# A change to a kernel

A Trainium2 kernel in Tile. Each change is traced through the code before it is run; then its result is given, and at the end why.

## The inputs

From the reference program:

~~~python
D_MODEL = 1024
BATCH = 1
SEQ = 512
DEPTH = 1
N_META = 16
CHUNK = 64
EPS = 1e-6
M_HEADS = 4
M_DV = D_MODEL // M_HEADS
M_DQK = M_DV // 2
M_QK = M_HEADS * M_DQK
M_V = M_HEADS * M_DV
CONV_W = 4
F_BIAS = 3.0
G_HEADS = 4
G_DV = D_MODEL // G_HEADS
G_DK = G_DV // 2
G_QK = G_HEADS * G_DK
G_V = G_HEADS * G_DV
G_RANK = 16
G_TAU = 16.0
D_FF = ((8 * D_MODEL + 3 * 256 - 1) // (3 * 256)) * 256
PROJ_WIDTHS = (M_QK, M_QK, M_V, M_HEADS, M_HEADS, M_V, G_QK, G_QK, G_V, G_RANK, G_V, D_MODEL, D_MODEL)
N_PROJ = sum(PROJ_WIDTHS)
kernel_name = 'hybrid_mlstm_gla_block'
_drawn_inputs = setup_inputs
def setup_inputs(seed: int = 0) -> dict:
    key = jax.random.key(seed)
    ks = jax.random.split(key, 24)
    f32 = jnp.float32
    nrm = lambda k, shape, s: jax.random.normal(k, shape, f32) * s
    m_gate_b = jnp.stack([nrm(ks[6], (DEPTH, M_HEADS), 0.01),
                          F_BIAS + nrm(ks[7], (DEPTH, M_HEADS), 0.1)], axis=1)
    return {
        'x': nrm(ks[0], (BATCH, SEQ, D_MODEL), 1.0),
        'meta_tokens': nrm(ks[1], (N_META, D_MODEL), 1.0),
        'norm1_g': 1.0 + nrm(ks[2], (DEPTH, D_MODEL), 0.02),
        'w_in': nrm(ks[3], (DEPTH, D_MODEL, N_PROJ), D_MODEL ** -0.5),
        'conv_w': nrm(ks[4], (DEPTH, CONV_W, 2 * M_QK), CONV_W ** -0.5),
        'conv_b': nrm(ks[5], (DEPTH, 2 * M_QK), 0.01),
        'm_gate_b': m_gate_b,
        'g_a2': nrm(ks[8], (DEPTH, G_RANK, G_QK), G_RANK ** -0.5),
        'g_a2_b': nrm(ks[9], (DEPTH, G_QK), 0.01),
        'm_head_g': 1.0 + nrm(ks[10], (DEPTH, M_HEADS, M_DV), 0.02),
        'g_head_g': 1.0 + nrm(ks[11], (DEPTH, G_HEADS, G_DV), 0.02),
        'w_branch_m': nrm(ks[12], (DEPTH, M_V, D_MODEL), M_V ** -0.5),
        'w_branch_g': nrm(ks[13], (DEPTH, G_V, D_MODEL), G_V ** -0.5),
        'w_out': nrm(ks[14], (DEPTH, D_MODEL, D_MODEL), D_MODEL ** -0.5),
        'norm2_g': 1.0 + nrm(ks[15], (DEPTH, D_MODEL), 0.02),
        'w_ff_gate': nrm(ks[16], (DEPTH, D_MODEL, D_FF), D_MODEL ** -0.5),
        'w_ff_up': nrm(ks[17], (DEPTH, D_MODEL, D_FF), D_MODEL ** -0.5),
        'w_ff_down': nrm(ks[18], (DEPTH, D_FF, D_MODEL), D_FF ** -0.5),
        'final_g': 1.0 + nrm(ks[19], (D_MODEL,), 0.02),
    }
def setup_inputs(seed=0):
    import zlib
    import numpy as np
    out = dict(_drawn_inputs(seed))
    spreads = {}
    factors = {'norm1_g': 3.193,
     'conv_b': 64.0,
     'g_a2_b': 39.11,
     'm_head_g': 64.0,
     'g_head_g': 40.166,
     'norm2_g': 11.451,
     'final_g': 22.794}
    for name, (base, spread) in spreads.items():
        noise = np.random.default_rng([zlib.crc32(name.encode()), seed]).standard_normal(out[name].shape)
        drawn = base * np.exp(spread * noise) if base else spread * noise
        out[name] = __import__('jax').numpy.asarray(drawn.astype(out[name].dtype))
    for name, factor in factors.items():
        out[name] = (out[name] * factor).astype(out[name].dtype)
    return out
~~~

## The kernel

This version passes the check below. Parts that the changes do not touch are left out, as marked.

~~~python
import math
from contextlib import ExitStack
import concourse.bass as bass
import concourse.tile as tile
from concourse import mybir
from concourse._compat import with_exitstack
F32 = mybir.dt.float32
F32R = mybir.dt.float32r
I32 = mybir.dt.int32
AF = mybir.ActivationFunctionType
ALU = mybir.AluOpType
PSUM = bass.MemoryType.PSUM
P = 128
D = 1024
KT = 8
NM = 16
NS = 512
NT = NM + NS
HALF = NT // 2
H = 4
DFF = 2816
FT = DFF // P
# ... lines 23 to 28 left out
C_N1, C_N2, C_FG = 0, 8, 16
# ... lines 30 to 35 left out
NPAR = C_ID + 128
K_MADD, K_M01, K_SEL = 0, 512, 1024
NCON = K_SEL + 8
# ... lines 39 to 41 left out
HA = NT - 256
# ... lines 43 to 45 left out
def job_list():
    one = lambda *a: [(x,) for x in a]
# ... lines 48 to 51 left out
    two = lambda n, i: [((n, 2 * i), (n, 2 * i + 1))]
# ... lines 53 to 55 left out
    o += two("gm", 0) + two("gm", 1) + g(0) + two("gm", 2) + two("gm", 3)
    for i in range(4):
        o += bm(i)
    q, v, r = ([g(h)[i] for h in range(H)] for i in range(3))
    o += [q[1], v[1], q[2], r[1], v[2], q[3], v[3], r[2], r[3]]
    for i in range(4):
        o += two("gg", i)
    o += one(*(("bg", m) for m in bgs))
    for i in range(4):
# ... lines 65 to 73 stand in the diff
DN0 = UNITS.index(("down", 0))
# ... lines 75 to 81 stand in the diff
    return (CH * c, CH * c + CH) if c < NCK - 1 else (NT - CH, NT)
# ... lines 83 to 89 stand in the diff
    cnt = [0]
    def nm(s):
        cnt[0] += 1
        return f"{s}_{cnt[0]}"
    cpool = ctx.enter_context(tc.tile_pool(name="cpool", bufs=1))
    wpool = ctx.enter_context(tc.tile_pool(name="wpool", bufs=3))
    tpool = ctx.enter_context(tc.tile_pool(name="tpool", bufs=NTT))
    psum = ctx.enter_context(tc.tile_pool(name="psum", bufs=8, space=PSUM))
    def tt(dt=F32, n=NT, p=P):
        t = tpool.tile([P, TW], dt, tag="t", name=nm("t"))
        return t[:p, :n]
    def bank():
        return psum.tile([P, 512], F32, tag="b", name=nm("b"))
    table = [None]
    def act(o, i, func, **kw):
        want = TABLE.get(func)
        if want is not None and table[0] not in want:
            table[0] = want[0]
            if func != AF.Silu:
                S.preload_act_table_set(want[0])
        S.activation(o, i, func, **kw)
    class Box:
# ... lines 112 to 118 stand in the diff
            return
        w = next(e[0], 0)
        if w == 0:
            q.remove(e)
        else:
            e[1] = w - 1
# ... lines 125 to 132 stand in the diff
        mixers.append([gen, 0])
    def drain():
        while side or mixers:
            tick()
    raws, splits = {}, {}
    job_ix, unit_ix, item_ix, n_raw, n_mix = [0], [0], [0], [0], [0]
    ready = [0]
    lr = lambda t, j: t[:, j * NS:(j + 1) * NS]
    mixw = {}
    def load_raw(u):
# ... lines 143 to 158 stand in the diff
        splits[u] = [whi(raws[u])]
    def split_lo(u):
        splits[u].append(wlo(raws.pop(u), splits[u][0]))
    def fetch_mix():
        if n_mix[0] < len(MIXED):
            u = MIXED[n_mix[0]]
            n_mix[0] += 1
            st = mixw[u] = Box()
            st.w = {}
            st.f = wpool.tile([P, D], F32, tag="wf", name=nm("wf"), bufs=2)
            nc.sync.dma_start(lr(st.f, 1), lr(wst[u + 1], 0))
            G.dma_start(lr(st.f, 1), lr(wst[u + 1], 1), accum_op=ALU.add)
# ... lines 171 to 173 left out
    def e_hi(u):
        mixw[u].eh = whi(raws[u + 1])
    def e_lo(u):
        st = mixw[u]
        two_parts(st, st.eh, wlo(raws[u + 1], st.eh), "p7", "p4")
    def s2(u):
        b = raws.pop(u + 1)
        V.tensor_tensor(lr(mixw[u].f, 0), lr(b, 0), lr(b, 1), ALU.add)
    def a_hi(u):
        mixw[u].ah = whi(raws[u])
    def a_lo(u):
        st = mixw[u]
        two_parts(st, st.ah, wlo(raws[u], st.ah), "q1", "p2")
    def s4(u):
        st = mixw[u]
        st.g = wpool.tile([P, NS], F32, tag="wg", name=nm("wg"), bufs=1)
        V.tensor_tensor(st.g, lr(st.f, 0), lr(raws.pop(u), 1), ALU.add)
    def f_hi(u):
        mixw[u].fh = whi(mixw[u].f)
    def f_lo(u):
        st = mixw[u]
        two_parts(st, st.fh, wlo(st.f, st.fh), "q6", "q5")
        st.f = None
        fetch_mix()
    def g_hi(u):
        st = mixw[u]
        st.gh = wpool.tile([P, NS], F32R, tag="wgh", name=nm("wgh"), bufs=1)
        S.copy(st.gh, st.g)
    def g_lo(u):
        st = mixw[u]
        t = wpool.tile([P, NS], F32R, tag="wgl", name=nm("wgl"), bufs=1)
        V.tensor_tensor(t, st.g, st.gh.bitcast(F32), ALU.subtract)
        st.g = None
        st.w["p3"] = st.gh, t
    PLAIN = {"s": [(split_hi, 2), (split_lo, 4)], "e": [(e_hi, 1), (e_lo, 3), (s2, 4)],
             "a": [(a_hi, 1), (a_lo, 3), (f_hi, 4), (s4, 5)]}
    EARLY = [(a_hi, 0), (a_lo, 1), (f_hi, 1), (s4, 2), (f_lo, 2)]
    FIRST = {"s": [(split_hi, ("p3", 0)), (split_lo, ("p3", 3))],
             "e": [(e_hi, ("p3", 0)), (e_lo, ("p3", 3)), (s2, ("q6", 2))]}
    SECOND = {"s": [(split_hi, ("p2", 0)), (split_lo, ("p2", 2))],
              "a": [(a_hi, ("p2", 0)), (a_lo, ("p2", 2)), (f_hi, ("q5", 0)), (s4, ("q5", 2))],
              "e": [(e_hi, ("p2", 0)), (e_lo, ("p2", 2)), (s2, ("q5", 2))]}
    def begin(*names, more=True):
        u, j = unit_ix[0], job_ix[0]
        assert JOBS[j] == names, (JOBS[j], names)
        unit_ix[0] += len(names)
        job_ix[0] += 1
# ... lines 221 to 226 stand in the diff
        n = item_ix[0] + 2
        if all(i[0] == "s" for i in ITEMS[n - 2:n + 1]) and len(names) == 1 and more:
            n += 1
        while tables and ready[0] < min(n, len(ITEMS)):
            kind, v = ITEMS[ready[0]]
            ready[0] += 1
            for f, at in tables.pop(0)[kind]:
                steps.setdefault(at, []).append(lambda f=f, v=v: f(v))
        return u, steps
    pend = {}
    def left(*names):
        for n in names:
            if n in pend:
                pend.pop(n)()
    def mm3(o, w, k, ah, al, c0, c1, first, last):
        w_h = w[0][:, k * P:(k + 1) * P]
        w_l = w[1][:, k * P:(k + 1) * P]
        T.matmul(o, w_h, ah[:, c0:c1], start=first, stop=False)
        T.matmul(o, w_h, al[:, c0:c1], start=False, stop=False)
        T.matmul(o, w_l, ah[:, c0:c1], start=False, stop=last)
    PENDING = {0: ["s5"], 1: ["mid", "c22"], 2: ["p3"], 3: ["c12"], 5: ["fin"]}
    def unit(name, outs, ah, al, extra=None):
        u, steps = begin(name)
        for k, fs in (extra or {}).items():
            steps[k // 2] = fs + steps.get(k // 2, [])
        if extra:
            steps = {k + 2 if k > 1 else k: v for k, v in steps.items()}
        w = splits.pop(u)
        for k in range(KT):
            for o, c0, c1 in outs:
                mm3(o, w, k, ah[k], al[k], c0, c1, k == 0, k == KT - 1)
            left(*PENDING.get(k, ()))
            for f in steps.get(k, ()):
                f()
            tick()
    def unit_all(name, banks=None, extra=None):
        ps = [b[:, :HALF] for b in banks or (bank(), bank())]
        scale = X.scale
        unit(name, [(ps[a], a * HALF, (a + 1) * HALF) for a in range(2)], X.h, X.l, extra)
        return ps, scale
    def unit_real(name, ah=None, al=None):
        o = bank()
        if ah is None:
# ... lines 270 to 274 left out
    SEVEN = ("q1", "q5", "q6", "p2", "p3", "p4", "p7")
    def seven(o, w, x, n, start, hook, c0, c1, ks=range(4)):
        wh, wl = w[n]
        xh_, xl_ = x[n]
        for k in ks:
            h, l = wh[:, k * P:(k + 1) * P], wl[:, k * P:(k + 1) * P]
            T.matmul(o, h, xh_[k][:, c0:c1], start=start and k == 0, stop=False, skip_group_check=not start)
            T.matmul(o, h, xl_[k][:, c0:c1], start=False, stop=False, skip_group_check=not start)
            T.matmul(o, l, xh_[k][:, c0:c1], start=False, stop=k == 3, skip_group_check=not start)
            hook(n, k)
    def pair(names, x, cols, sink, last_k=False):
        u, steps = begin(*names)
        w = mixw[u].w
        bz, bx, by = (bank()[:, :cols[1] - cols[0]] for _ in range(3))
        e = sink(bz, bx, by)
        todo = {("p7", 0): ["s5"], ("p7", 2): ["mid", "c22"], ("q6", 0): ["c12"], ("q6", 2): ["fin"]}
        mine = {("p3", 0): ["s1", "s7"], ("p4", 0): ["s2"], ("p2", 1): ["c21"], ("q5", 0): ["c11"]}
        if not last_k:
            steps.setdefault(("p7", 3), []).append(lambda: f_lo(u))
        else:
            steps.setdefault(("p2", 3), []).extend(steps.pop(("q6", 2), []))
        steps.setdefault(("q6", 1), []).append(lambda: g_hi(u))
        steps.setdefault(("p4", 1), []).append(lambda: g_lo(u))
        def hook(n, k):
            left(*todo.get((n, k), ()))
            for s in mine.get((n, k), ()):
                e.pop(s)()
            for f in steps.get((n, k), ()):
                f()
            if k % 2:
                tick()
        quiet = lambda n, k: None
        if last_k:
            for b, n in ((bx, "q1"), (bz, "p7"), (by, "p2")):
# ... lines 309 to 338 left out
    def sink_of(boxes, a_all, b_all, func=None):
        def sink(bz, bx, by):
# ... lines 341 to 347 left out
            def fin():
# ... lines 349 to 352 left out
            return dict(
# ... lines 354 to 358 left out
                c12=lambda: S.copy(a[:, m(a_all):], bx[:, h2]),
# ... lines 360 to 364 left out
    pr = cpool.tile([P, NPAR], F32, name="pr")
    ones = cpool.tile([P, P], F32, name="ones")
# ... lines 367 to 372 left out
    for v in range(2):
        raws[v] = wpool.tile([P, D], F32, tag="raw", name=nm("raw"), bufs=4)
# ... lines 375 to 397 left out
    def open_hpool():
        mpool_stack.close()
        hpool.append(apool_stack.enter_context(tc.tile_pool(name="hpool", bufs=6)))
# ... lines 401 to 419 left out
    w2 = [[wpool.tile([P, D], F32R, tag=t, name=nm(t), bufs=4) for t in ("whi", "wlo")] for _ in range(2)]
    def halves(v, j):
        hi, lo = w2[v]
        S.copy(lr(hi, j), lr(raws[v], j))
        V.tensor_tensor(lr(lo, j), lr(raws[v], j), lr(hi, j).bitcast(F32), ALU.subtract)
    for k in range(KT):
# ... lines 426 to 428 left out
        hi = tt(F32R)
        act(hi, xs[k], AF.Copy, scale=g)
        lo = tt(F32R)
# ... lines 432 to 435 left out
        splits[v] = w2[v]
# ... lines 437 to 443 left out
        for o, c0, c1 in ss:
            act(y0[:, c0:c1], o, AF.Ln, bias=b_eps, scale=1.0 / n)
        act(y0, y0, AF.Exp, scale=-0.5)
        V.tensor_tensor(t, y0, y0, ALU.mult)
        for o, c0, c1 in ss:
# ... lines 449 to 465 left out
        act(y, y, AF.Exp, scale=-0.5)
# ... lines 467 to 484 left out
    def normed_x():
        nh, nl = [], []
        for k in range(KT):
# ... lines 488 to 490 left out
            hi, lo = tt(F32R), tt(F32R)
# ... lines 492 to 501 left out
        X.h, X.l, X.scale = nh, nl, None
    def mixed_x(i):
# ... lines 504 to 506 left out
        c1, c2 = slice(0, HA), slice(256, NT)
# ... lines 508 to 516 left out
        def two(n, src, neg=False):
            hi, lo = tt(F32R, 2 * HA), tt(F32R, 2 * HA)
# ... lines 519 to 531 left out
        plus = lambda t, m, c: G.dma_start(three(t), mem(m, c), accum_op=ALU.add)
# ... lines 533 to 561 left out
        i, scale = ps
# ... lines 563 to 571 left out
        box.v = t
# ... lines 573 to 579 left out
        box.v = t
# ... lines 581 to 583 left out
        for i, scale in pss:
# ... lines 585 to 595 left out
    def gate_rows(ps):
# ... lines 597 to 612 left out
        act(r1, r1, AF.Exp, scale=-1.0)
# ... lines 614 to 648 left out
        rows = [a0]
        n_ix = 0
        for d in range(NCK):
            if d > 0:
                nxt = tt(p=32)
# ... lines 654 to 674 left out
    def conv(box, ps, m, isk):
# ... lines 676 to 681 left out
        c0 = 0 if isk else NM
# ... lines 683 to 689 left out
        box.v = a
    def conv_act(q, k, src):
# ... lines 692 to 700 left out
        for b, a in ((q, src[0].v), (k, src[1].v)):
            n = a.shape[1]
            hi, lo = tt(F32R, n), tt(F32R, n)
# ... lines 704 to 707 left out
        src[0].v = src[1].v = None
    def values(box, tail, vf, h, need_lo):
# ... lines 710 to 744 left out
        at = {r[:2]: i * P for i, r in enumerate(rest)}
        def pick(j):
            def f(c, vt):
                if (c, vt) in at:
                    return ta[:, at[c, vt]:at[c, vt] + P]
                return full[vt][j][:, c * P:(c + 1) * P]
            return f
        vf[0].v = vf[1].v = None
        box.v = pick(0), pick(1)
# ... lines 754 to 780 left out
        T.matmul(ss, onesr, sh, start=True, stop=False)
        T.matmul(ss, onesr, sl, start=False, stop=True)
# ... lines 783 to 789 left out
        act(y0, x, AF.Ln, scale=1.0 / 256.0)
        yield 1
        act(y0, y0, AF.Exp, scale=-0.5)
# ... lines 793 to 808 left out
    def part(y, k, j):
# ... lines 810 to 813 left out
        else:
            s, hi = y[k]
            lo = tt(F32R, NS)
# ... lines 817 to 833 left out
    def mlstm(h, q, k, v, gates, dst):
# ... lines 835 to 858 left out
        for i in range(NCK + 1):
            cur = None
            if i < NCK:
# ... lines 862 to 876 left out
                cur = sp, e, WOFF[i], n
# ... lines 878 to 938 left out
    def gla_decay(h, gq, gk, dk):
# ... lines 940 to 946 left out
        ps = [bank()[:, :HALF], bank()[:, :HALF]]
# ... lines 948 to 958 left out
        act(l, l, AF.Exp, scale=-1.0)
# ... lines 960 to 968 left out
        V.tensor_tensor(v4(b3), v4(bc), v4(bc)[:, :, mid - NM:mid - NM + 1].to_broadcast([P, 4, CH]), ALU.subtract)
        V.tensor_scalar(b3[:, :NM], bc[:, :NM], bc[:, NM // 2 - 1:NM // 2], None, op0=ALU.subtract)
        ex = apool.tile([P, 3, 4], F32, tag="ex", name=nm("ex"), bufs=2)
# ... lines 972 to 975 left out
        act(e2, b3, AF.Exp, scale=1.0 / TAU)
# ... lines 977 to 979 left out
        while gq.v is None or gk.v is None:
# ... lines 981 to 987 left out
    def gla(h, dk, v, gates, dst):
        while dk.v is None:
# ... lines 990 to 992 left out
        pk = bank()
# ... lines 994 to 998 left out
        S.copy(kit, pk)
        ap_ = bank()
        blk = lambda c: slice(CH * c, CH * c + CH)
# ... lines 1002 to 1006 left out
        while v.v is None:
# ... lines 1008 to 1010 left out
        Us = [bank(), bank()]
# ... lines 1012 to 1021 left out
        for c in range(4):
            U = Us[c // 2][:, 256 * (c % 2):256 * (c % 2) + 256]
            Sn = apool.tile([P, 256], F32, tag="S", name=nm("S"), bufs=2)
            act(Sn, U, AF.Copy, scale=ex[:, 2, c:c + 1])
# ... lines 1026 to 1028 left out
            Sp = apool.tile([P, 256], F32, tag="Sp", name=nm("Sp"), bufs=4)
            V.tensor_scalar(Sp, Sv, ex[:, 1, c:c + 1], None, op0=ALU.mult)
            Sps.append(Sp)
            yield 2
        yield 2
        o = [bank(), bank()]
        for c in range(4):
            for vt in range(2):
                T.matmul(o[vt][:, blk(c)], gv(c, vt), att[:, blk(c)], start=True, stop=False)
                T.matmul(o[vt][:, blk(c)], Sps[c][:, vt * P:(vt + 1) * P], qd[:, blk(c)], start=False, stop=True)
            yield 1
        yield 1
        run(head_out(o, None, C_GG, gates, h, dst))
    def box():
        b = Box()
        b.v = None
# ... lines 1045 to 1050 stand in the diff
    def opening():
        for i in range(24):
            T.matmul(ps_g[0][:, :P], onesr, onesr, start=True, stop=True)
        begin(("gates", 0), more=False)
        steps = begin(("mq", 0), more=False)[1]
        for k in range(KT):
            for v, ps in enumerate((ps_g, ps_q)):
                for a in range(2):
                    mm3(ps[a][:, :HALF], splits[v], k, xh[k], xl[k], a * HALF, (a + 1) * HALF, k == 0, k == KT - 1)
        for v in range(2):
            splits.pop(v)
        return steps
    late = opening()
    nc.sync.dma_start(pr[:, C_A2:C_ID], par[:, C_A2:C_ID])
    nc.sync.dma_start(cn[:, :NS], con[:, K_MADD:K_MADD + NS])
    nc.sync.dma_start(cn[:, NS:], con[:, K_SEL:])
    X.scale = rstd
    ps_q = [p[:, :HALF] for p in ps_q]
    run(row_norm())
    L2, R2 = slice(0, 256), slice(256, NS)
    def put(names, hi, lo):
        for j, n in enumerate(names):
            mg[n][0].append(hi[:, j * 256:(j + 1) * 256])
            mg[n][1].append(lo[:, j * 256:(j + 1) * 256])
    def lower(o, src, hi):
        V.scalar_tensor_tensor(o, src, 0.5, hi.bitcast(F32), ALU.mult, ALU.subtract)
    def upper_mix(k):
        b = mo[k].v
        c = tt(n=NS)
        V.tensor_tensor(c[:, L2], b[:, L2], b[:, R2], ALU.subtract)
        mo[k].c = c
        (q, q_), (f, f_) = ((t[:, L2], t[:, R2]) for t in (tt(F32R, NS), tt(F32R, NS)))
        act(q, b[:, L2], AF.Copy, scale=0.5)
        yield 1
        act(f, c[:, L2], AF.Copy, scale=0.5)
        lower(q_, b[:, L2], q)
        put(("q1",), q, q_)
        yield 1
        lower(f_, c[:, L2], f)
        put(("q5",), f, f_)
    def lower_mix(k):
        b, b1, c = mo[k + 4].v, mo[k].v, mo[k].c
        h = tt(F32R, NS)
        act(h, b, AF.Copy, scale=0.5)
        t = c[:, R2]
        V.tensor_tensor(t, b[:, R2], b1[:, R2], ALU.subtract)
        d = tt(n=NS)
        V.scalar_tensor_tensor(d[:, L2], c[:, L2], -1.0, b[:, R2], ALU.mult, ALU.subtract)
        p = tt(F32R, NS)
        p, p_ = p[:, L2], p[:, R2]
        act(p, t, AF.Copy, scale=0.5)
        l = tt(F32R, NS)
        lower(l, b, h)
        put(("p2", "p3"), h, l)
        V.scalar_tensor_tensor(d[:, R2], d[:, L2], -1.0, b[:, L2], ALU.mult, ALU.subtract)
        yield 1
        dh, dl = tt(F32R, NS), tt(F32R, NS)
        act(dh, d, AF.Copy, scale=0.5)
        lower(p_, t, p)
        put(("p7",), p, p_)
        yield 1
        lower(dl, d, dh)
        put(("q6", "p4"), dh, dl)
        mo[k].v = mo[k + 4].v = mo[k].c = None
    def branch(box, ps, sg, add=None, then=None):
        t = sg.v
        V.scalar_tensor_tensor(t, t, 1.0, ps, ALU.add, ALU.mult)
        if add is not None:
            V.tensor_tensor(t, t, add.v, ALU.add)
            add.v = None
        box.v = t
        sg.v = None
        if then is not None:
            yield from then
# ... lines 1125 to 1127 left out
    merged = [box() for _ in range(8)]
    gm, gg = [box() for _ in range(8)], [box() for _ in range(8)]
    mg = {n: ([], []) for n in SEVEN}
    mo = [box() for _ in range(8)]
# ... lines 1132 to 1151 left out
    held = {}
    def hold(what, i, boxes, func):
        held[what] = held.get(what, []) + [unit_real((what, i))]
        if i == 0:
            run(gates_of(boxes[:1], held.pop(what), func))
        elif i == 1:
            run(gates_of(boxes[1:], held.pop(what), func))
        elif i % 2:
            run(gates_of(boxes, held.pop(what), func))
    def joined(y, k, j):
        while y[k] is None:
            tick()
        if not isinstance(y[k], tuple):
            part(y, k, 0)
        if j and len(y[k]) == 2:
            part(y, k, 1)
    def first_two(names, y):
        (u, s0), (v, s1) = begin(names[0], more=False), begin(names[1], more=False)
        w = splits.pop(u), splits.pop(v)
        os = bank(), bank()
        for k in range(KT):
            for j in (k, k + 1, k + 2):
                if j < KT and (j == k or y[j] is not None):
                    joined(y, j, j < k + 2)
            for o, ws in zip(os, w):
                mm3(o, ws, k, y[k][0], y[k][1], 0, NS, k == 0, k == KT - 1)
            for q in (2 * k, 2 * k + 1):
                left(*PENDING.get(q, ()))
                for f in (s0, s1)[q // 8].get(q % 8, ()):
                    f()
                tick()
        return os
# ... lines 1184 to 1193 left out
    for job in JOBS[2:]:
# ... lines 1195 to 1197 left out
        if len(job) == 2:
            if what == "gm" and i == 0:
                while X.ready < 2:
                    tick()
# ... lines 1202 to 1207 left out
            elif what == "gv":
                pair(job, X.w, ALL, sink_of(b.vf, True, True))
            elif what == "gr":
                pair(job, X.w, REAL, sink_of(b.gates, False, False, AF.Silu))
            else:
                if what == "gg" and i == 6:
                    run(some_parts(yg, 2))
                elif what == "gm" and i == 4:
                    run(some_parts(ym, 4))
                pair(job, X.w, REAL, sink_of({"gm": gm, "gg": gg}[what][i:i + 2], False, False, AF.Tanh))
        elif what == "mq":
            b = head("m", i)
            b.src = [box(), box()]
            run(conv(b.src[0], unit_all(job[0]), i, False))
        elif what == "mk":
            b = head("m", i)
            if i == 0:
                b.src = [box(), box()]
                run(conv(b.src[0], (ps_q, rstd), 0, False))
                run(gate_rows(([p[:, :HALF] for p in ps_g], rstd)))
            run(conv(b.src[1], unit_all(job[0], *((ps_k, late) if i == 0 else ())), 4 + i, True))
            run(conv_act(b.q, b.k, b.src))
        elif what == "mv":
            run(evac_all(head("m", i // 2).vf[i % 2], unit_all(job[0])))
            if i == 4:
                run(mixed_x(0))
                run(mixed_x(1))
            elif i == 1:
                run(normed_x())
            elif i == 2:
                fetch_mix()
                fetch_mix()
# ... lines 1240 to 1245 stand in the diff
        elif what == "bg":
            if i == 3:
                load_x(0)
            run(branch(mo[i], branch_unit(job[0], yg), gg[i], merged[i],
                       upper_mix(i) if i < 4 else lower_mix(i - 4)))
    del ym, yg, xh, xl, gts
    X.w = X.h = X.l = None
    apool_stack.close()
    fpool = ctx.enter_context(tc.tile_pool(name="fpool", bufs=2))
    def ft(dt=F32):
        return fpool.tile([P, NS], dt, tag="f", name=nm("f"), bufs=8)
    hres, hf = [], ([], [])
    acc = []
    def add_square(m, src):
        sq = tt(n=NS)
        act(sq, src, AF.Square)
        yield 1
        if m < 2 or m == 6:
            acc.append(sq)
        elif m < 6:
            G.dma_start(acc[m % 2], sq, accum_op=ALU.add)
        else:
            V.tensor_tensor(sq, sq, acc.pop(), ALU.add)
            V.tensor_tensor(acc[0], acc[0], acc.pop(), ALU.add)
            V.tensor_tensor(acc[0], acc[0], sq, ALU.add)
    def residual(m, t):
        hres.append(t)
        g = pr[:, C_N2 + m:C_N2 + m + 1]
        a, b = tt(F32R, NS), tt(F32R, NS)
        act(a, t, AF.Copy, scale=g)
        V.scalar_tensor_tensor(b, t, g, a.bitcast(F32), ALU.mult, ALU.subtract)
        hf[0].append(a)
        hf[1].append(b)
        yield 2
        yield from add_square(m, t)
    def sink_out(m):
        def sink(bz, bx, by):
            lo, hi = slice(0, 256), slice(256, NS)
            a, b, s, r = ft(), ft(), tt(n=NS), tt(n=NS)
            xa, xb = xres.pop(m), xres.pop(m + 1)
            load_x(m + 2)
            minus = lambda o, x, y: V.scalar_tensor_tensor(o, x, -1.0, y, ALU.mult, ALU.subtract)
            def fin():
                run(residual(m, a))
                run(residual(m + 1, b))
            return dict(
                s1=lambda: V.tensor_tensor(s[:, lo], bx, xa[:, lo], ALU.add),
                s7=lambda: S.copy(s[:, hi], bz),
                s2=lambda: V.tensor_tensor(r[:, lo], bx, xb[:, lo], ALU.subtract),
                s5=lambda: V.tensor_tensor(r[:, hi], bx, xb[:, hi], ALU.subtract),
                c21=lambda: minus(b[:, lo], bz, r[:, lo]),
                c11=lambda: V.tensor_tensor(a[:, lo], by, s[:, lo], ALU.add),
                c22=lambda: minus(b[:, hi], s[:, hi], r[:, hi]),
                c12=lambda: V.tensor_tensor(a[:, hi], bx, xa[:, hi], ALU.add), fin=fin)
# ... lines 1300 to 1302 left out
    while len(hf[1]) < 6:
        tick()
    rs2 = box()
    def norm2():
        yield 1
        sh, sl = tt(F32R, NS), tt(F32R, NS)
        S.copy(sh, acc[0])
        V.tensor_tensor(sl, acc[0], sh.bitcast(F32), ALU.subtract)
        yield 3
        ps = bank()
        T.matmul(ps, onesr, sh, start=True, stop=False)
        T.matmul(ps, onesr, sl, start=False, stop=True)
        yield 3
        rs2.v = rsqrt_mean([(ps, 0, NS)], float(D), NS)
        acc.clear()
    ff = [None] * FT
    def swiglu(m, og, ou):
        while rs2.v is None:
# ... lines 1321 to 1327 left out
        G.tensor_tensor(t2, t1, t2, ALU.mult)
        ff[m] = t2
    HS = NS // 2
    xw = {}
    hx = [[fpool.tile([P, 2, NS], F32, tag="hx", name=nm("hx"), bufs=2) for _ in range(2)] for _ in range(1)][0]
    def operands():
        while rs2.v is None:
# ... lines 1335 to 1338 left out
        def high(n, src, neg=False):
            hi = tt(F32R, NS)
            if neg:
                act(three(hi), src, AF.Copy, scale=-1.0)
            else:
                S.copy(three(hi), src)
            xw[n][0].extend(three(hi)[:, j] for j in range(2))
            return n, src, hi, neg
        def low(n, src, hi, neg):
            lo = tt(F32R, NS)
            if neg:
                V.scalar_tensor_tensor(three(lo), src, -1.0, three(hi).bitcast(F32), ALU.mult, ALU.subtract)
            else:
                V.tensor_tensor(three(lo), src, three(hi).bitcast(F32), ALU.subtract)
            xw[n][1].extend(three(lo)[:, j] for j in range(2))
        for k in (0, 2):
            b1, b2 = hx
            for b, m in ((b1, k), (b2, k + 4)):
                for j in range(2):
                    V.scalar_tensor_tensor(b[:, j], hres[m + j], pr[:, C_N2 + m + j:C_N2 + m + j + 1], rs2.v,
                                           ALU.mult, ALU.mult)
                    yield 2
            b11, b12, b21, b22 = b1[:, :, :HS], b1[:, :, HS:], b2[:, :, :HS], b2[:, :, HS:]
            t1, t3 = (three(tt(n=NS)) for _ in range(2))
            a = high("q1", b11)
            V.tensor_tensor(t1, b11, b12, ALU.subtract)
            yield 2
            low(*a)
            a = high("q5", t1)
            yield 1
            V.tensor_tensor(t3, b22, b12, ALU.subtract)
            yield 1
            low(*a)
            a = high("p7", t3)
# ... lines 1373 to 1376 left out
            a = high("q6", t1, True)
            yield 1
            V.tensor_tensor(t3, t1, b21, ALU.subtract)
            yield 1
            low(*a)
            a = high("p4", t3)
            b = high("p2", b21)
            yield 2
            low(*a)
            a = high("p3", b22)
# ... lines 1387 to 1391 left out
    def sink_ff(m):
        def sink(bz, bx, by):
            s, r = tt(n=NS), tt(n=NS)
            c, g = tt(n=NS), tt(n=NS)
            lo, hi = slice(0, HS), slice(HS, NS)
            def fin():
                V.tensor_tensor(c, c, g, ALU.mult)
                ff[m] = c
            return dict(
                s7=lambda: S.copy(s[:, lo], bz), s1=lambda: S.copy(s[:, hi], bx), s2=lambda: S.copy(r[:, lo], bx),
                s5=lambda: S.copy(r[:, hi], bx),
                c21=lambda: V.tensor_tensor(c[:, lo], bz, r[:, lo], ALU.add),
                c11=lambda: V.tensor_tensor(g[:, lo], by, s[:, hi], ALU.add),
                c22=lambda: V.tensor_tensor(c[:, hi], s[:, lo], r[:, hi], ALU.add),
                mid=lambda: act(g[:, lo], g[:, lo], AF.Silu), c12=lambda: act(g[:, hi], bx, AF.Silu), fin=fin)
        return sink
    for m in range(NSTD):
        og = unit_real(("fg", m), hf[0], hf[1])
        if m == 0:
            while side:
                tick()
            run(norm2())
            run(operands())
        ou = unit_real(("fu", m), hf[0], hf[1])
        run(swiglu(m, og, ou))
# ... lines 1417 to 1497 stand in the diff
        V.tensor_scalar(x, ps, D * EPS, -0.5 / D, op0=ALU.add, op1=ALU.mult)
        act(y, y, AF.Exp, scale=-0.5)
        yield 1
        V.tensor_tensor(t, y, y, ALU.mult)
        V.tensor_tensor(t, t, x, ALU.mult)
        V.scalar_tensor_tensor(y, t, 1.5, y, ALU.add, ALU.mult)
        yield 1
        for j in range(4):
            g = hgain[j, a]
            V.tensor_tensor(g, g, y.unsqueeze(1).to_broadcast([P, 2, HS]), ALU.mult)
# ... lines 1508 to 1533 stand in the diff
    f = {n: np.asarray(v, dtype=v.dtype) for n, v in inputs.items()}
    x = np.concatenate([f["meta_tokens"], f["x"][0]], axis=0)
    xT = np.ascontiguousarray(x.T).reshape(KT, P, NT)
    w = f["w_in"][0]
    units = []
    def feat(mat, c0, c1):
        for c in range(c0, c1, P):
            units.append(mat[:, c:c + P].reshape(-1, P, P).transpose(1, 0, 2).reshape(P, -1))
    gw = np.zeros((D, P), w.dtype)
# ... lines 1543 to 1546 left out
    feat(gw, 0, P)
    first = dict(mq=0, mk=512, mv=1024, mo=2056, gq=3080, gk=3592, gv=4104, gr=5144, gm=6168, gg=7192)
    for what, i in UNITS[1:UNITS.index(("out", 0))]:
        if what in first:
            feat(w, first[what] + P * i, first[what] + P * i + P)
        else:
            feat(f["w_branch_m" if what == "bm" else "w_branch_g"][0], P * i, P * i + P)
    feat(f["w_out"][0], 0, D)
    a, b = f["w_ff_gate"][0], f["w_ff_up"][0]
# ... lines 1556 to 1566 stand in the diff
    par[:, C_N1:C_N1 + 8] = cols(f["norm1_g"][0])
    par[:, C_N2:C_N2 + 8] = cols(f["norm2_g"][0])
    par[:, C_FG:C_FG + 8] = cols(f["final_g"])
    cw = f["conv_w"][0]
    for m in range(8):
        par[:, C_CW + 4 * m:C_CW + 4 * m + 4] = cw[:, m * P:(m + 1) * P].T
    par[:, C_CB:C_CB + 8] = cols(f["conv_b"][0])
    par[:, C_MG:C_MG + 8] = cols(f["m_head_g"][0].reshape(-1))
    par[:, C_GG:C_GG + 8] = cols(f["g_head_g"][0].reshape(-1))
    par[:, C_A2B:C_A2B + 4] = cols(f["g_a2_b"][0])
    par[16:20, C_BG] = f["m_gate_b"][0, 0]
    par[48:52, C_BG] = f["m_gate_b"][0, 1]
    for q in (0, 32, 64):
        par[q:q + 16, C_A2:C_A2 + 512] = f["g_a2"][0]
    con = np.zeros((P, NCON), np.float32)
    par[:, C_ID:C_ID + P] = np.eye(P)
    keep = np.zeros((P, NS), bool)
    for c in range(NCK):
        j0, j1 = jrange(c)
        key = np.arange(*kwin(c))[:, None]
        qry = np.arange(j0, j1)[None, :] + NM
        keep[:, j0:j1] = (key <= qry) & (key >= CH * c)
    con[:, K_MADD:K_MADD + NS] = np.where(keep, 0.0, -1e30)
    con[:, K_M01:K_M01 + NS] = np.arange(P)[:, None] <= np.arange(NS)[None, :] % CH
# ... lines 1591 to 1597 stand in the diff
    from concourse.bass_utils import run_bass_kernel_spmd
    arrays = _pack(inputs)
    nc = bacc.Bacc("TRN2", target_bir_lowering=False, num_devices=1, dynamic_dma_scratch_size=2048)
    args = [nc.dram_tensor(n, a.shape, mybir.dt.from_np(a.dtype), kind="ExternalInput").ap()
            for n, a in arrays.items()]
    args.append(nc.dram_tensor("out", (8, P, NS), F32, kind="ExternalOutput").ap())
    with tile.TileContext(nc) as tc:
        hybrid_block(tc, *args)
    r = run_bass_kernel_spmd(nc, [arrays], core_ids=[0])
    o = r.results[0]["out"]
    return np.ascontiguousarray(o.reshape(D, NS).T).reshape(1, NS, D)
~~~

## The check

Each version is built for the chip and then run in the instruction-level simulator with its race detector on. The run must end, and the outputs must be finite and agree with the reference within bounds. A version can fail by a data race, a semaphore race, a deadlock, NaN or inf, wrong values, a read of memory that it has not written, or a refusal by the build. The simulator fills memory that was never written with NaN and refuses most reads of bytes that still belong to an earlier tile. Tile gives a tile its slot at its first write; tiles of one tag take their slots in the order in which the code first writes them, while other ready work may be reordered; a deadlock over slots is found when the kernel is built.

## Change 1, to the kernel above

~~~diff
--- before.py
+++ after.py
@@ -65,9 +65,13 @@
         o += two("out", i)
     for m in range(FT):
         o += one(("fg", m), ("fu", m)) if m < NSTD else [(("fg", m), ("fu", m))]
-    for i in range(22):
+    for i in range(len(CHUNKS)):
         o += one(("down", i))
     return o
+FH = FT // 2
+ORDER = ("q1", "q5", "p2", "p7", "q6", "p4", "p3")
+CHUNKS = [(n, 0, k, min(2, FH - k)) for n in ORDER[:-1] for k in range(0, FH, 2)] + [
+    ("p3", i, k, n) for i in range(4) for k, n in ((0, 8), (8, 3))]
 JOBS = job_list()
 UNITS = [u for j in JOBS for u in j]
 NUNITS = len(UNITS)
@@ -75,7 +79,6 @@
 MIXED = [UNITS.index(j[0]) for j in JOBS if len(j) == 2]
 ITEMS = [i for j in JOBS for i in ([("s", UNITS.index(j[0]))] if len(j) == 1 else
                                    [("e", UNITS.index(j[0])), ("a", UNITS.index(j[0]))])]
-DSEQ = [(m, k) for k in range(FT) for m in (0, 1)] + [(m, k) for m in range(2, 8) for k in range(FT)]
 def jrange(c):
     return max(0, CH * c - NM), min(NS, CH * c + CH - NM)
 def kwin(c):
@@ -83,7 +86,7 @@
 WOFF = [sum(NS - jrange(j)[0] for j in range(i)) for i in range(NCK)]
 WTOT = WOFF[NWH]
 @with_exitstack
-def hybrid_block(ctx: ExitStack, tc: tile.TileContext, xT, xr, wst, par, con, out):
+def hybrid_block(ctx: ExitStack, tc: tile.TileContext, xT, xr, wst, wdn, par, con, out):
     nc = tc.nc
     V, S, G, T = nc.vector, nc.scalar, nc.gpsimd, nc.tensor
     ctx.enter_context(tc.manual_schedule())
@@ -112,7 +115,7 @@
         pass
     X = Box()
     X.w = None
-    side, mixers = [], []
+    side, mixers, slow = [], [], []
     def advance(q, e):
         if e[1] > 0:
             e[1] -= 1
@@ -125,8 +128,9 @@
     def tick():
         for e in list(side):
             advance(side, e)
-        if mixers:
-            advance(mixers, mixers[0])
+        for q in (mixers, slow):
+            if q:
+                advance(q, q[0])
     def run(gen):
         side.append([gen, 0])
     def mix(gen):
@@ -143,16 +147,29 @@
         while n_raw[0] <= u and n_raw[0] < NUNITS:
             v = n_raw[0]
             r = raws[v] = wpool.tile([P, D], F32, tag="raw", name=nm("raw"), bufs=4)
-            nc.sync.dma_start(r, wst[v])
+            if v < DN0:
+                nc.sync.dma_start(r, wst[v])
+            else:
+                raws[v] = load_chunk(r, *CHUNKS[v - DN0])
             if v - 1 in MIXED:
                 G.dma_start(lr(r, 0), lr(wst[v - 1], 0), accum_op=ALU.add)
             n_raw[0] += 1
+    dsum = {}
+    def load_chunk(r, name, i, k, n):
+        src = dsum[name]
+        if name == "p3":
+            r = r[:, :n * P]
+            nc.sync.dma_start(r, src[i, :, k * P:(k + n) * P])
+        else:
+            r = r[:, :n * NS]
+            nc.sync.dma_start(r.rearrange("p (k n) -> p k n", k=n), src[k:k + n].rearrange("k p n -> p k n"))
+        return r
     def whi(src):
-        t = wpool.tile([P, D], F32R, tag="whi", name=nm("whi"), bufs=4)
+        t = wpool.tile([P, D], F32R, tag="whi", name=nm("whi"), bufs=4)[:, :src.shape[1]]
         S.copy(t, src)
         return t
     def wlo(src, hi):
-        t = wpool.tile([P, D], F32R, tag="wlo", name=nm("wlo"), bufs=4)
+        t = wpool.tile([P, D], F32R, tag="wlo", name=nm("wlo"), bufs=4)[:, :src.shape[1]]
         V.tensor_tensor(t, src, hi.bitcast(F32), ALU.subtract)
         return t
     def split_hi(u):
@@ -221,6 +238,8 @@
         steps = {}
         item_ix[0] += len(names)
         tables = [PLAIN] if len(names) == 1 else [FIRST, SECOND]
+        if u >= DN0:
+            tables = [PLAIN, PLAIN]
         if names == (("bg", 7),):
             tables = [dict(PLAIN, a=EARLY)]
         load_raw(u + 5)
@@ -1045,6 +1064,23 @@
         return b
     X.h, X.l, X.scale, X.ready = xh, xl, None, 0
     xdram = ctx.enter_context(tc.tile_pool(name="xdram", bufs=4, space=bass.MemoryType.DRAM))
+    dsum.update(q1=wdn[0], p2=wdn[1], p4=wdn[3], p3=xdram.tile([4, P, FH * P], F32, name="s4", bufs=1))
+    for n in ("q5", "p7", "q6"):
+        dsum[n] = xdram.tile([FH, P, NS], F32, name="sum_" + n, bufs=1)
+    def down_sums():
+        def plus(dst, a, b):
+            nc.sync.dma_start(dst, a)
+            yield 20
+            G.dma_start(dst, b, accum_op=ALU.add, max_dma_last_dim=8192)
+        for n, a, b in (("q5", wdn[2], wdn[3]), ("p7", wdn[2], wdn[0]), ("q6", dsum["q5"], wdn[0])):
+            for k in range(0, FH, 2):
+                c = slice(k, min(k + 2, FH))
+                yield from plus(dsum[n][c], a[c], b[c])
+        for i in range(4):
+            for k in range(0, FH, 4):
+                c = slice(k, min(k + 4, FH))
+                rows = lambda s: s[c, :, i * P:(i + 1) * P].rearrange("k p n -> p k n")
+                yield from plus(dsum["p3"][i].rearrange("p (k n) -> p k n", k=FH)[:, c], rows(dsum["q6"]), rows(wdn[1]))
     X.pos = [xdram.tile([2, P, NT], F32, tag="pos", name=nm("pos")) for _ in range(4)]
     X.neg = [xdram.tile([2, P, HA], F32, tag="neg", name=nm("neg")) for _ in range(4)]
     ps_g, ps_q, ps_k = ([bank(), bank()] for _ in range(3))
@@ -1240,6 +1276,8 @@
         elif what == "mo":
             hold(what, i, head("m", i // 2).gates, AF.Tanh)
         elif what == "bm":
+            if i == 0:
+                slow.append([down_sums(), 0])
             while not hpool:
                 tick()
             run(branch(merged[i], branch_unit(job[0], ym), gm[i]))
@@ -1417,81 +1455,93 @@
     while "p4" not in xw or len(xw["p4"][1]) < 4:
         tick()
     del hf
-    first = DN0
-    fsp = {}
-    def split_f(k, part):
-        if k < FT:
-            if part == 0:
-                hi = tt(F32R, NS)
-                S.copy(hi, ff[k])
-                fsp[k] = [hi]
-            else:
-                lo = tt(F32R, NS)
-                V.tensor_tensor(lo, ff[k], fsp[k][0].bitcast(F32), ALU.subtract)
-                fsp[k].append(lo)
-                ff[k] = None
+    xd = {n: [None] * FH for n in ORDER}
+    LO, HI = slice(0, HS), slice(HS, NS)
+    def make_sum(n, k):
+        if n in ("q1", "p2", "p3"):
+            return
+        t, b = ff[k], ff[k + FH]
+        if n == "q5":
+            V.tensor_tensor(t[:, LO], t[:, LO], t[:, HI], ALU.subtract)
+        elif n == "p7":
+            V.tensor_tensor(t[:, HI], b[:, HI], t[:, HI], ALU.subtract)
+        elif n == "q6":
+            V.scalar_tensor_tensor(t[:, LO], t[:, LO], -1.0, b[:, HI], ALU.mult, ALU.subtract)
+        else:
+            V.scalar_tensor_tensor(t[:, LO], t[:, LO], -1.0, b[:, LO], ALU.mult, ALU.subtract)
+    def make_op(n, k, part):
+        if k < 0 or k >= FH:
+            return
+        src = ff[k + FH if n in ("p2", "p3") else k][:, HI if n in ("p7", "p3") else LO]
+        if part == 0:
+            make_sum(n, k)
+        elif part == 1:
+            xd[n][k] = tt(F32R, NS)
+            S.copy(xd[n][k][:, LO], src)
+        else:
+            V.tensor_tensor(xd[n][k][:, HI], src, xd[n][k][:, LO].bitcast(F32), ALU.subtract)
+            if n in ("p4", "p3"):
+                ff[k + FH if n == "p3" else k] = None
     def early_parts():
-        for k in range(3):
-            yield 1
-            split_f(k, 0)
-            yield 1
-            split_f(k, 1)
+        for k in range(FH):
+            make_op("q1", k, 1)
+            make_op("q1", k - 1, 2)
+            yield 1
+        make_op("q1", FH - 1, 2)
     for m in range(NSTD, FT):
         if m == FT - 1:
             run(early_parts())
         pair((("fg", m), ("fu", m)), xw, (0, HS), sink_ff(m))
-    while side:
-        tick()
     left("s5", "mid", "c22")
     held.clear()
-    down_steps = {}
-    def block(o, flat, c0, c1, prefetch=True):
-        m, k = DSEQ[flat]
-        u = first + flat // KT
-        if u not in held:
-            held.clear() if m < 7 else None
-            held[u] = splits.pop(u)
-            down_steps["now"] = begin(("down", u - first))[1]
-        mm3(o, held[u], flat % KT, fsp[k][0], fsp[k][1], c0, c1, k == 0, k == FT - 1)
-        if prefetch:
-            for f in down_steps["now"].get(flat % KT, ()):
-                f()
-        tick()
-    def down(o, m, c0, c1, prefetch=True):
-        for k in range(FT):
-            block(o, m * FT + k, c0, c1, prefetch)
     hsum = [box(), box()]
     hgain = {}
-    def out_res(m, o, c0, c1):
-        t = hres[m][:, c0:c1]
-        V.tensor_tensor(t, t, o, ALU.subtract)
-        yield 1
-        for a in range(c0 // HS, c1 // HS):
-            u = t[:, a * HS - c0:(a + 1) * HS - c0]
-            sq = tt(n=HS)
-            act(sq, u, AF.Square)
-            if m % 2 == 0:
-                hgain[m // 2, a] = tt(n=NS).rearrange("p (j n) -> p j n", j=2)
-            act(hgain[m // 2, a][:, m % 2], u, AF.Copy, scale=pr[:, C_FG + m:C_FG + m + 1])
-            yield 1
-            if m == 0 or m == 7:
-                if m == 7:
-                    hsum[a].w = sq
-                else:
-                    hsum[a].v = sq
-            else:
-                V.tensor_tensor(hsum[a].v, hsum[a].v, sq, ALU.add)
-    def final(a, o):
-        yield 16
+    for b in hsum:
+        b.n, b.w = 0, None
+    def done(m, a):
+        u = hres[m][:, a * HS:(a + 1) * HS]
+        sq = tt(n=HS)
+        act(sq, u, AF.Square)
+        if (m // 2, a) not in hgain:
+            hgain[m // 2, a] = tt(n=NS).rearrange("p (j n) -> p j n", j=2)
+        act(hgain[m // 2, a][:, m % 2], u, AF.Copy, scale=pr[:, C_FG + m:C_FG + m + 1])
+        yield 1
+        if hsum[a].v is None:
+            hsum[a].v = sq
+        elif (m, a) == (6, 1):
+            hsum[a].w = sq
+        else:
+            V.tensor_tensor(hsum[a].v, hsum[a].v, sq, ALU.add)
+        hsum[a].n += 1
+    acc = {}
+    def out_of(n, i):
+        return acc[n][i // 2][:, i % 2 * HS:(i % 2 + 1) * HS]
+    def update(m, c, n, i, sign, last=False):
+        t = hres[m][:, c]
+        V.tensor_tensor(t, t, out_of(n, i), ALU.add if sign > 0 else ALU.subtract)
+        if last:
+            run(done(m, int(c is HI)))
+    E, O = lambda i: 2 * i, lambda i: 2 * i + 1
+    EVAC = {"q1": [(E, LO, -1, False)], "q5": [(O, HI, 1, False)], "p2": [(E, LO, -1, True)],
+            "p7": [(O, HI, 1, False)], "q6": [(E, HI, -1, False), (O, LO, 1, False), (O, HI, 1, True)],
+            "p4": [(O, LO, 1, True)], "p3": [(E, HI, -1, True)]}
+    INTO = {"q6": "q1", "p4": "p7", "p3": "q5"}
+    def evac_out(n, i):
+        for f, c, sign, last in EVAC[n]:
+            update(f(i), c, n, i, sign, last)
+            yield 1
+    def final(a):
+        while hsum[a].n < 8 - a:
+            yield 1
         ps = bank()[:, :HS]
         for c in (slice(0, P), slice(P, HS)):
-            T.matmul(ps[:, c], ones, hsum[a].v[:, c], start=c.start == 0, stop=False, skip_group_check=True)
-        while o.v is None:
-            yield 1
-        yield from out_res(7, o.v, a * HS, (a + 1) * HS)
-        yield 1
-        for c in (slice(0, P), slice(P, HS)):
-            T.matmul(ps[:, c], ones, hsum[a].w[:, c], start=False, stop=True, skip_group_check=True)
+            T.matmul(ps[:, c], ones, hsum[a].v[:, c], start=c.start == 0, stop=a == 0, skip_group_check=True)
+        if a == 1:
+            while hsum[1].w is None:
+                yield 1
+            yield 1
+            for c in (slice(0, P), slice(P, HS)):
+                T.matmul(ps[:, c], ones, hsum[a].w[:, c], start=False, stop=True, skip_group_check=True)
         yield 1
         y, t, x = tt(n=HS), tt(n=HS), tt(n=HS)
         act(y, ps, AF.Ln, bias=b_eps, scale=1.0 / D)
@@ -1508,26 +1558,69 @@
             q = S if j % 2 else nc.sync
             q.dma_start(out[2 * j:2 * j + 2, :, a * HS:(a + 1) * HS].rearrange("m p n -> p m n"), g)
             yield 1
-    os = [bank(), bank()]
-    for k in range(FT):
-        split_f(k + 3, 0)
-        for m in range(2):
-            block(os[m], 2 * k + m, 0, NS)
-        split_f(k + 3, 1)
-        if k == 0:
-            left("p3", "c12", "fin")
-    for m in range(2):
-        run(out_res(m, os[m], 0, NS))
-    for m in range(2, 7):
-        o = bank()
-        down(o, m, 0, NS)
-        run(out_res(m, o, 0, NS))
-    for a in range(2):
-        o = bank()[:, :HS]
-        ob = box()
-        run(final(a, ob))
-        down(o, 7, a * HS, (a + 1) * HS, a == 0)
-        ob.v = o
+    flat = [0]
+    def down_block(n, i, k, cur):
+        o = out_of(n, i)
+        w = cur.w
+        j = cur.at
+        fresh = n not in INTO and k == 0 and i % 2 == 0
+        for step, (ws, xs_) in enumerate(((0, LO), (0, HI), (1, LO))):
+            T.matmul(o, w[ws][:, j * P:(j + 1) * P], xd[n][k][:, xs_], start=fresh and step == 0,
+                     stop=step == 2 and k == FH - 1, skip_group_check=True)
+        for f in cur.steps.get(j, ()):
+            f()
+        cur.at += 1
+        flat[0] += 1
+        if flat[0] % 2 == 0:
+            tick()
+    unit_no = [0]
+    def next_chunk():
+        cur = Box()
+        name, _, _, size = CHUNKS[unit_no[0]]
+        u, steps = begin(("down", unit_no[0]))
+        top = (size if name == "p3" else 4 * size) - 1
+        cur.steps = {}
+        for at, fs in steps.items():
+            cur.steps.setdefault(min(at, top), []).extend(fs)
+        unit_no[0] += 1
+        cur.w, cur.at = splits.pop(u), 0
+        return cur
+    def evac_all_out(n):
+        for i in range(4):
+            yield from evac_out(n, i)
+    for x, n in enumerate(ORDER):
+        if n in INTO:
+            acc[n] = acc.pop(INTO[n])
+        else:
+            acc[n] = [bank(), bank()]
+        nxt = ORDER[x + 1] if x + 1 < len(ORDER) else None
+        if n != "p3":
+            for k in range(FH):
+                if k % 2 == 0:
+                    cur = next_chunk()
+                for i in range(4):
+                    down_block(n, i, k, cur)
+                    if i == 0:
+                        make_op(nxt, k, 0)
+                        make_op(nxt, k, 1)
+                    elif i == 2:
+                        make_op(nxt, k - 1, 2)
+                if x == 0 and k == 0:
+                    left("p3", "c12", "fin")
+                xd[n][k] = None
+            make_op(nxt, FH - 1, 2)
+            run(evac_all_out(n))
+        else:
+            for i in range(4):
+                for k in range(FH):
+                    if k in (0, 8):
+                        cur = next_chunk()
+                    if i == 3 and k == 2:
+                        run(final(1))
+                    down_block(n, i, k, cur)
+                    if i == 1 and k == 0:
+                        run(final(0))
+                run(evac_out(n, i))
     drain()
 def _pack(inputs):
     import numpy as np
@@ -1556,11 +1649,8 @@
     for m in range(FT):
         feat(a, P * m, P * m + P)
         feat(b, P * m, P * m + P)
-    dn = f["w_ff_down"][0]
-    dn = dn.reshape(FT, P, 8, P)
-    dn = np.stack([dn[k, :, m] for m, k in DSEQ]).reshape(22, KT, P, P)
-    for u in range(22):
-        units.append(dn[u].transpose(1, 0, 2).reshape(P, D))
+    dn = f["w_ff_down"][0].reshape(2, FH, P, 4, 2, P)
+    wdn = np.ascontiguousarray(dn.transpose(4, 0, 1, 2, 3, 5)).reshape(4, FH, P, NS)
     wst = np.ascontiguousarray(np.stack(units))
     par = np.zeros((P, NPAR), np.float32)
     cols = lambda v: v.reshape(-1, P).T
@@ -1591,7 +1681,7 @@
     for h in range(H):
         con[[16 + h, 48 + h], K_SEL + h] = 1.0
         con[[80 + h, 112 + h], K_SEL + H + h] = 1.0
-    return dict(xT=xT, xr=x, wst=wst, par=par, con=con)
+    return dict(xT=xT, xr=x, wst=wst, wdn=wdn, par=par, con=con)
 def kernel(**inputs):
     import numpy as np
     import concourse.bacc as bacc
~~~

### Trace

**1. Diff, in order.**
- `job_list`: 44 `down` jobs replace 22. `ORDER` and `CHUNKS` are added and `DSEQ` goes.
- Signature: a new input `wdn`.
- `slow` queue, advanced by `tick`.
- `load_raw`/`load_chunk`: `raw` slots filled from `wdn` or DRAM sums. `whi`/`wlo` are cut to the source width.
- `begin`: two PLAIN tables for down units.
- `dsum`, `down_sums`: four DRAM tiles built by copy plus accumulating DMA.
- Start of `down_sums` at `bm` 0.
- Tail: seven-product down projection, with `xd` tiles (tag `t`), `acc` banks (tag `b`), `done`, `update`, `final`.
- `_pack`: `wdn` in (4, 11, 128, 512).

**2. Weight indexing.** `dn.reshape(2, FH, P, 4, 2, P)` is (half, k, p, i, parity, col). After `transpose(4, 0, 1, 2, 3, 5)` the leading index is 2·parity + half. So `wdn[0]`=W11 and `wdn[1]`=W12 (even output blocks), `wdn[2]`=W21 and `wdn[3]`=W22 (odd). Each row k holds four blocks of 128 columns, one per i. A chunk of two k's is 1024 wide, so block j=4·(k%2)+i. `cur.at` counts exactly that. For `p3` a chunk is (i, 8 k's) then (i, 3 k's), and `if k in (0, 8)` matches. Count: 6·6+8=44. Dictionary order xT, xr, wst, wdn, par, con matches the signature.

**3. Algebra.** The old code subtracted W·ff from `hres`, so that is the target. Let B11, B12 be `ff[k]` LO, HI and B21, B22 those of `ff[k+11]`.
- Operands: q1=B11; q5=B11−B12; p2=B21; p7=B22−B12; q6=−(B11−B12)−B22; p4=−q6−B21=B11−B12+B22−B21; p3=B22.
- Weights: q5=W21+W22, p7=W21+W11, q6=W21+W22+W11, p4=W22, p3=q6+W12.
- Even LO: −q1−p2=−(W11B11+W12B21). Correct.
- Even HI takes −(q1+q6)−(q5+p3). q5+q6 is (W21+W22)(−B22) + W11(B12−B11−B22); adding q1 and p3 leaves W11B12+W12B22. Correct.
- Odd LO takes +(q1+q6)+(p7+p4). W21: B12−B11−B22+B22−B12=−B11. W22: B12−B11−B22+B11−B12+B22−B21=−B21. W11: B11+B12−B11−B22+B22−B12=0. Correct.
- Odd HI takes q5+p7+(q1+q6). W21: B11−B12+B22−B12+B12−B11−B22=−B12. W22: −B22. W11: 0. Correct.

The `last` flags fall on p2, q6, p4 and p3, each the final addition to its quarter.

**4. In-place sums.** Could a sum overwrite a half before its low part is taken? `make_op("q5", 0, 0)` changes `ff[0]` LO at q1, k=0, and q1's low part was traced by `early_parts`. p7 changes HI, whose last other reader is q5's sum. q6 and p4 change LO one product later each, and the previous low part is closed by `make_op(nxt, FH - 1, 2)`. `ff[k]` becomes None after p4, and p3 reads only `ff[k + FH]`. Closed.

**5. `early_parts` without `while side: tick()`.** It needs 12 ticks. A pair visits 7·4 hooks and ticks on odd k, giving 14 if every product is hooked; lines 309 to 338 are left out. Even fewer would be topped up by two ticks per k in the q1 loop. `ff[21]` is set by `fin` after k=0 of q1, and `make_sum` first touches it at k=10.

**6. PSUM.** Banks: q1, q5, p2, p7 take two each, 8 against `bufs=8`. The last pair's three are read out at k=0 of q1, before later banks are needed. q6, p4, p3 inherit. `final` comes after p2's and the others' banks are evacuated. Do halves wipe each other? `fresh` gives start only at k=0, even i, first step. The PSUM page of the Trainium skill says that clears the bits of the whole 2 KiB bank; the odd i then finds clear bits and overwrites, and later products add. q6 into q1's bank uses start=False with bits still set. Correct. Renaming `acc` is safe for the evacuations: q1's generator needs four ticks, finished long before `acc.pop("q1")`; p7's runs inside q6's 22 ticks. V reads one PSUM operand per instruction. Tile orders the evacuation of p3's i=0 against the writes of i=1 in the same bank.

**7. Slots of weights.** At `begin(DN0)`, items through DN0+1 are split; raws DN0+2 to DN0+5 are four, with `bufs=4`. The two tables split DN0+2 and DN0+3, so `whi` holds DN0..DN0+3, four. Thereafter one item per begin. Clamped steps: for a size-3 chunk `top`=2, and dict order keeps hi before lo. `raws` holds only the written slice, and `whi` reads `src.shape[1]` columns, so no unwritten columns are read.

**8. Tag `t`.** `NTT` is left out. The old tail held 44 split tiles, 8 `hgain`, two sums and temporaries, about 57. The new one holds 22 `ff`, about 13 `xd`, up to 8 `hgain` and temporaries. In the last pair: about 24 live from `ff` and sinks, 28 from `xw`, plus one early tile per tick, while each finished product frees four per two ticks; about 54. No growth beyond the old peak.

**9. DRAM sums before their loads.** A load traced before its sum would read NaN. `down_sums` makes 3·6+4·3=30 steps of 20 ticks: q5 complete at 120, p7 at 240, q6 at 360, p3 at 600. After `bm` 0 come the other branch units, head pairs, `gg`, `bg`, `out`, and 22 ff blocks at 14 or 16 ticks each; the ff part alone exceeds 300 and the rest is near 370. q5's loads begin at the second down unit, p7's and q6's later. p3 is loaded first about 31 down units in, some 115 ticks further, so near 780 against 600. Exact job order is partly unseen, but the margin is wide. `q6` reads `dsum["q5"]` traced earlier, and Tile orders accumulate after copy. The DMA page's warning about unordered accumulates is met by that wait.

**10. DMA forms.** Accumulation is on `G`, the SWDGE path that the skill requires. p3's copy is [128, 4, 128] on both sides, the last of each i [128, 3, 128]. `max_dma_last_dim=8192` is a builder option whose unit and limit the skill does not state; no visible line refuses it. The three `sum_` tiles bear different names, as with `cpool`'s untagged tiles.

**11. `final`.** For a=0 eight `done` calls (even from p2, odd from p4) reach `n < 8`. For a=1 it waits for seven, then for `w` from (6, 1), the last. `hgain` halves are written before `n` rises. The first matmul clears the bank and the second 128 columns overwrite; `w` is added to both. `drain` finishes the generators.

**12. Weighing.** No fault was followed to the end. The riskiest new access is the load of `dsum["p3"]`, closed by the tick count of step 9; next is the option of step 10. The forecast is a pass.

Verdict before the run: it passes the check (chance of passing: 77 in 100).

### Result

The version passed the check.

## Why change 1 passed

A near version was refused by the build:

~~~text
ValueError: This dma_start needs 177 read and 89 write descriptors per DMA engine (16 in use): one per contiguous run of the last dimension (two reads per run, because it accumulates), plus one for the semaphore. On the nc.gpsimd queue each engine's descriptor ring holds 127 (dynamic_dma_scratch_size / 16 - 1). Split it into several dma_starts, or make the runs longer. Too many descriptors (out, then in_) for APs s4_190 and wdn with shapes [1408, 1, 128] and [128, 11, 128]; aps [[128, 1408], [1, 1], [1, 128]] and [[512, 128], [65536, 11], [1, 128]]
  Generated at kernel.py:1277
  line 1679, in kernel: with tile.TileContext(nc) as tc:
~~~

From that version to this one (the hunks that bear on the fault; 12 others are left out):

~~~diff
--- before.py
+++ after.py
@@ -1065,4 +1068,18 @@
     for n in ("q5", "p7", "q6"):
         dsum[n] = xdram.tile([FH, P, NS], F32, name="sum_" + n, bufs=1)
+    def down_sums():
+        def plus(dst, a, b):
+            nc.sync.dma_start(dst, a)
+            yield 20
+            G.dma_start(dst, b, accum_op=ALU.add, max_dma_last_dim=8192)
+        for n, a, b in (("q5", wdn[2], wdn[3]), ("p7", wdn[2], wdn[0]), ("q6", dsum["q5"], wdn[0])):
+            for k in range(0, FH, 2):
+                c = slice(k, min(k + 2, FH))
+                yield from plus(dsum[n][c], a[c], b[c])
+        for i in range(4):
+            for k in range(0, FH, 4):
+                c = slice(k, min(k + 4, FH))
+                rows = lambda s: s[c, :, i * P:(i + 1) * P].rearrange("k p n -> p k n")
+                yield from plus(dsum["p3"][i].rearrange("p (k n) -> p k n", k=FH)[:, c], rows(dsum["q6"]), rows(wdn[1]))
     X.pos = [xdram.tile([2, P, NT], F32, tag="pos", name=nm("pos")) for _ in range(4)]
     X.neg = [xdram.tile([2, P, HA], F32, tag="neg", name=nm("neg")) for _ in range(4)]
@@ -1271,16 +1290,4 @@
     X.w = X.h = X.l = None
     apool_stack.close()
-    def down_sums():
-        def plus(dst, a, b):
-            nc.sync.dma_start(dst, a)
-            yield 24
-            G.dma_start(dst, b, accum_op=ALU.add, max_dma_last_dim=8192)
-        for n, a, b in (("q5", wdn[2], wdn[3]), ("p7", wdn[2], wdn[0]), ("q6", dsum["q5"], wdn[0])):
-            for k in range(0, FH, 2):
-                c = slice(k, min(k + 2, FH))
-                yield from plus(dsum[n][c], a[c], b[c])
-        for i in range(4):
-            rows = lambda s: s[:, :, i * P:(i + 1) * P].rearrange("k p n -> p k n")
-            yield from plus(dsum["p3"][i].rearrange("p (k n) -> p k n", k=FH), rows(dsum["q6"]), rows(wdn[1]))
     fpool = ctx.enter_context(tc.tile_pool(name="fpool", bufs=2))
     def ft(dt=F32):
~~~

The easiest break was the Pool-queue accumulate into `dsum["p3"]`. The message prints the rule: one descriptor per contiguous run of the last dimension, two reads per run for an accumulate, one more for the semaphore, and at most `dynamic_dma_scratch_size / 16 - 1` per engine. With `dynamic_dma_scratch_size=2048` that is 127.

The near version built each `s4` quarter in one call, `s[:, :, i * P:(i + 1) * P]`. Its source `[128, 11, 128]` has 128·11=1408 runs, since adjacent k lie 65536 elements apart. Over 16 engines that is 88, hence 2·88+1=177 reads and 88+1=89 writes. Only the reads pass 127.

Here `for k in range(0, FH, 4)` with `c = slice(k, min(k + 4, FH))` gives k-runs of 4, 4 and 3. Four give 512 runs, 32 per engine, 65 reads and 33 writes; three give 24 per engine, 49 and 25.

The `q5`, `p7` and `q6` sums take whole rows of at most two k's. The near version issued the same calls earlier in its generator, and the refusal named only `s4_190`.

Splitting adds steps, 30 instead of 22, and the generator now starts at `bm` 0 on `slow`. The pass shows that the sums are written before their loads in the simulator. The chip was not run.

The trace in hindsight. The pass was forecast, but the deciding place was not closed. Step 10 tested the queue and the shape `[128, 4, 128]`, then said of `max_dma_last_dim=8192` that "no visible line refuses it"; it never set descriptors against `dynamic_dma_scratch_size=2048`. The missing count is 65 reads against 127.

Recounted: 44 chunks, the algebra of step 3, 12 ticks in step 5, 28 `xw` tiles, 30 sum steps, 114 ticks to the first `p3` load.

Steps 5, 8 and 9 rested partly on left-out lines: hook calls, `NTT`, the job order. The result settles the slot doubt of step 8 at the build and the order doubt of step 9 in the simulator.

To carry over. When an accumulating DMA on the Pool queue takes a strided slice, count its contiguous runs per engine, double them for reads, add one, and compare with the ring that the kernel's `dynamic_dma_scratch_size` allows.
